# A change to a kernel

A Trainium2 kernel in raw Bass. Each change is traced through the code before it is run; then its result is given, and at the end why.

## The inputs

From the reference program:

~~~python
D_MODEL = 1024
BATCH = 1
SEQ = 512
DEPTH = 2
GRID_W = 64
CTX_LEN = 256
D_MIX = D_MODEL
BRANCH_W = D_MIX // 2
A_HEADS = 8
A_QK = BRANCH_W // (2 * A_HEADS)
A_V = 2 * A_QK
CONV_W = 3
C_HEADS = 8
C_HEAD_DIM = BRANCH_W // C_HEADS
NA_KH = 8
NA_KW = 16
D_GROUPS = 8
D_GROUP_W = BRANCH_W // D_GROUPS
Q_BLOCK = 128
ROPE_BASE = 10000.0
EPS = 1e-6
N_EVEN = (DEPTH + 1) // 2
N_ODD = DEPTH // 2
EVEN_IN = 8 * BRANCH_W
ODD_IN = 6 * BRANCH_W
DEPTH_2 = 1
SSD_HEADS = 8
SSD_HEAD_DIM = 64
SSD_D = SSD_HEADS * SSD_HEAD_DIM
SSD_GROUPS = 2
SSD_STATE = 128
SSD_CONV = 4
SSD_CHUNK = 128
SSD_CONV_DIM = SSD_D + 2 * SSD_GROUPS * SSD_STATE
SSD_COLS = SSD_D + SSD_CONV_DIM + SSD_HEADS
RWKV_HEADS = 8
RWKV_HEAD_DIM = 64
RWKV_D = RWKV_HEADS * RWKV_HEAD_DIM
DECAY_LORA = 64
AAA_LORA = 64
GATE_LORA = 128
RWKV_COLS = 3 * RWKV_D + DECAY_LORA + AAA_LORA + GATE_LORA
RWKV_GN_EPS = 64e-5
D_MIX_2 = SSD_D + RWKV_D
D_IN = SSD_COLS + RWKV_COLS
D_FF = 2816
FFN_CONV = 3
NORM_EPS = 1e-6
def setup_inputs(seed=0):
    out = dict(first_inputs(seed))
    for name, value in second_inputs(seed + 1).items():
        if name != "x":
            out[name + "_2"] = value
    return out
def setup_inputs(seed=0):
    import zlib
    import numpy as np
    out = dict(_drawn_inputs(seed))
    spreads = {}
    factors = {'lam_a': 8.0,
     'rpb_c': 6.343,
     'ssd_conv_b_2': 3.525,
     'ssd_d_2': 3.027,
     'rwkv_w2_2': 8.0,
     'rwkv_a0_2': 4.118,
     'rwkv_k_k_2': 3.667,
     'rwkv_k_a_2': 2.803,
     'rwkv_ln_w_2': 3.634,
     'rwkv_ln_b_2': 8.0,
     'ffn_conv_b_2': 3.793}
    for name, (base, spread) in spreads.items():
        noise = np.random.default_rng([zlib.crc32(name.encode()), seed]).standard_normal(out[name].shape)
        drawn = base * np.exp(spread * noise) if base else spread * noise
        out[name] = __import__('jax').numpy.asarray(drawn.astype(out[name].dtype))
    for name, factor in factors.items():
        out[name] = (out[name] * factor).astype(out[name].dtype)
    return out
~~~

## The kernel

This version passes the check below. Parts that the changes do not touch are left out, as marked.

~~~python
import math
from contextlib import ExitStack
import concourse.bass as bass
import numpy as np
from concourse import mybir
F32 = mybir.dt.float32
F32R = mybir.dt.float32r
ALU = mybir.AluOpType
ACT = mybir.ActivationFunctionType
AX = mybir.AxisListType
P = 128
D = 1024
KD = D // P
S = 512
L = 256
TX = S // P
TC = L // P
NT = TX + TC
ST = S + L
BW = 512
FT = BW // P
EPS = 1e-6
BANK = 512
A_HEADS = 8
A_QK = 32
# ... lines 26 to 40 left out
SSD_HEADS = 8
# ... lines 42 to 46 left out
FF_T = D_FF // P
class Steps:
    def __init__(self, eng, sem, base=0):
        self.eng, self.sem, self.base, self.n = eng, sem, base, 0
    def inc(self, instruction):
        self.n += 1
        instruction.then_inc(self.sem, 1)
        return self.n
    def link(self, instruction):
        self.inc(instruction)
        self.eng.wait_ge(self.sem, self.base + self.n)
# ... lines 58 to 77 left out
def bank(env, b, width=BANK, at=0):
    return env.PS[:, b * BANK + at : b * BANK + at + width]
CW = 256
# ... lines 81 to 83 left out
        self.env, self.prefix, self.offset = env, prefix, offset
# ... lines 85 to 88 left out
class Ring:
    def __init__(self, env, name, source, chunks, parts, ahead=False):
        self.env, self.nc, self.source, self.chunks, self.parts = env, env.nc, source, chunks, parts
        self.hi_done, self.lo_done = env.semaphore(name + "_weights_hi"), env.semaphore(name + "_weights_lo")
# ... lines 93 to 117 left out
    def hi(self, act, i, s, freed=None):
        act.wait_ge(self.env.raw_in[s], self.base[s] + 16 + 16 * i)
        if freed is not None:
            act.wait_ge(*freed)
        self.nc.scalar.copy(self.slot(2 * i + s, s)[:, 0], self.env.raw[s][:]).then_inc(self.hi_done, 1)
    def lo(self, eng, c, s, on=None):
        eng.wait_ge(self.hi_done, c + 1)
        parts = self.slot(c, s)
        (on or self.nc.gpsimd).tensor_tensor(parts[:, 1], self.env.raw[s][:], parts[:, 0].bitcast(F32), ALU.subtract).then_inc(
            self.lo_done, 1)
# ... lines 128 to 133 left out
    def transposed(self, s, f, out, tokens, cols=P):
# ... lines 135 to 137 left out
    def transposed_step(self, s, f, out, tokens, k, cols=P):
# ... lines 139 to 145 left out
        env = self.env
# ... lines 147 to 157 left out
def weight_halves(env, name, offsets, order=(0, 1)):
    wide = [env.at(f"{name}_half{i}", [P, 2, KD, BANK], F32R, offset) for i, offset in enumerate(offsets)]
    return wide, [wide[order[c // 2]][:, :, :, c % 2 * CW : (c % 2 + 1) * CW] for c in range(D // CW)]
def split_hi(env, mix, g, t, tok=None):
    tok = env.tok if tok is None else tok
    return env.nc.scalar.copy(tok[:, 0, g * FT : (g + 1) * FT, t * P : (t + 1) * P], mix[g][:, :, t * P : (t + 1) * P])
def split_lo(env, eng, mix, g, t, tok=None):
    tok = env.tok if tok is None else tok
    cols = slice(t * P, (t + 1) * P)
    hi = tok[:, 0, g * FT : (g + 1) * FT, cols].bitcast(F32)
    return eng.tensor_tensor(tok[:, 1, g * FT : (g + 1) * FT, cols], mix[g][:, :, cols], hi, ALU.subtract)
def stage_out(env, name, streams, mix, ring, wide, next_ring, lead, home_free, junk, first_side=0, split_tiles=1, begun=0):
    nc = env.nc
    jobs = [(x, t, t0 + t, gate, gain, shift) for x, n, t0, gate, gain, shift in streams for t in range(n)]
# ... lines 172 to 174 left out
    lead_chunks, lead_tokens = lead
    sem = lambda n: env.semaphore(f"{name}_{n}")
    mix_hi, mix_lo, product, squared, based, root_ready, gated, added = (
        sem("mix_hi"), sem("mix_lo"), sem("product"), sem("squared"), sem("based"), sem("root"), sem("gated"), sem("added"))
    resquared, reroot, inverse, scaled, turned, affine_done, hi_done, lo_done, step = (
        sem("resquared"), sem("reroot"), sem("inverse"), sem("scaled"), sem("turned"), sem("affine"), sem("hi_done"), sem("lo_done"),
        sem("step"))
    ss = junk[:, D + 2 * P : D + 2 * P + 4 * tiles].rearrange("p (t x) -> p t x", x=4)
    y, diag = junk[:, 0:D], [junk[:, D + j * P : D + (j + 1) * P] for j in range(2)]
    out = lambda i, h=0, n=2: env.PS[:, (2 * (i % 2) + h) * BANK : (2 * (i % 2) + h + n) * BANK]
    back = lambda i: env.PS[:, (4 + 2 * (i % 2)) * BANK : (6 + 2 * (i % 2)) * BANK].rearrange("p (k t) -> p k t", t=P)
# ... lines 186 to 192 stand in the diff
    with nc.Block() as block:
        @block.sync
        def _(sp):
            for s in range(2):
                sp.wait_ge(ring.lo_done, ring.chunks - 1 + s)
# ... lines 198 to 204 stand in the diff
        def _(act):
            def split(i):
                for g in range(groups(i)):
                    split_hi(env, mix, g, jobs[i][2]).then_inc(mix_hi, 1)
            def square(i, h):
                if done[i, h] > 1:
                    act.wait_ge(squared, done[i, h] - 1)
                act.wait_ge(product, done[i, h])
                nc.scalar.activation(
                    y[:, h * BANK : (h + 1) * BANK], out(i, side(i, h), 1), ACT.Square, scale=D**-0.5, accum_out=ss[:, i, h : h + 1]).then_inc(squared, 1)
            def root(i):
                act.wait_ge(squared, done[i, 1])
                act.wait_ge(based, i + 1)
                nc.scalar.activation(ss[:, i, 1:2], ss[:, i, 1:2], ACT.Sqrt, bias=ss[:, i, 0:1]).then_inc(root_ready, 1)
            def norm(i):
                x, t = jobs[i][0:2]
                act.wait_ge(added, i + 1)
                nc.scalar.activation(y, x[:, t, :], ACT.Square, scale=D**-0.5, accum_out=ss[:, i, 2:3]).then_inc(resquared, 1)
                act.wait_ge(resquared, i + 1)
                nc.scalar.activation(ss[:, i, 2:3], ss[:, i, 2:3], ACT.Sqrt, bias=env.eps[:]).then_inc(reroot, 1)
# ... lines 225 to 227 left out
                nc.scalar.activation(diag[i % 2], env.ident[:], ACT.Copy, scale=ss[:, i, 2:3]).then_inc(scaled, 1)
            def hi(i):
                act.wait_ge(affine_done, i + 1)
# ... lines 231 to 239 stand in the diff
                if i == tiles - 2:
                    for s in range(2):
# ... lines 242 to 256 left out
        def _(pe):
            def multiply(i, h, turned_tile=None):
                for c in (half_chunk(i, h), half_chunk(i, h) + 1):
                    pe.wait_ge(ring.lo_done, c + 1)
                if i >= split_tiles:
                    pe.wait_ge(mix_lo, splits(i + 1))
                if h == 0 and i >= 2:
# ... lines 264 to 270 stand in the diff
                    for n, (wp, tp) in enumerate(PASSES):
                        m = nc.tensor.matmul(
                            out(i, side(i, h), 1), env.tok[:, tp, k, cols(i)], wide[side(i, h)][:, wp, k, :], start=step_k == 0 and n == 0, stop=step_k == KD - 1 and n == 2)
# ... lines 274 to 284 left out
            for n in range(2 * lead_chunks):
                c, f = n // 2, n % 2
                if f == 0:
                    pe.wait_ge(next_ring.lo_done, c + 1)
                pe.wait_ge(added, tiles - 1 + c)
                pe.wait_ge(lo_done, lead_tokens // P)
# ... lines 291 to 297 stand in the diff
                            bank(env, n, lead_tokens), next_ring.parts[c][:, wp, k, f * P : (f + 1) * P], env.tok[:, tp, k, 0:lead_tokens],
                            start=k == 0 and i == 0, stop=k == KD - 1 and i == 2)
        @block.vector
        def _(dve):
            st = Steps(dve, step)
            def split(i):
                for g in range(groups(i)):
                    dve.wait_ge(mix_hi, splits(i) + g + 1)
                    split_lo(env, nc.vector, mix, g, jobs[i][2]).then_inc(mix_lo, 1)
            def residual(i):
                x, t, _at, gate = jobs[i][0:4]
                r = ss[:, i, 1:2]
                dve.wait_ge(squared, done[i, 0])
                nc.vector.tensor_scalar(ss[:, i, 0:1], ss[:, i, 0:1], EPS, None, ALU.add).then_inc(based, 1)
                dve.wait_ge(root_ready, i + 1)
                st.link(nc.vector.reciprocal(r, r))
                nc.vector.scalar_tensor_tensor(out(i), out(i), r, gate, ALU.mult, ALU.mult).then_inc(gated, 1)
                dve.wait_ge(gated, i + 1)
                nc.vector.tensor_tensor(x[:, t, :], out(i), x[:, t, :], ALU.add).then_inc(added, 1)
            def invert(i):
                q = ss[:, i, 2:3]
                dve.wait_ge(reroot, i + 1)
                nc.vector.reciprocal(q, q).then_inc(inverse, 1)
            def affine(i):
# ... lines 322 to 324 left out
                if shift is not None:
                    st.link(m)
                    m = nc.vector.tensor_tensor(back(i), back(i), wide_column(shift), ALU.add)
                m.then_inc(affine_done, 1)
            def lo(i):
# ... lines 330 to 338 stand in the diff
                residual(i)
                invert(i)
                residual(i + 1)
                affine(i)
                if i < tiles - 2:
                    lo(i)
                invert(i + 1)
                affine(i + 1)
                if i == tiles - 2:
                    lo(i)
                lo(i + 1)
E_Z, E_G, E_O, E_Q, E_K = range(5)
EVEN_EARLY, EVEN_LATE, EVEN_BEGUN = 8, 6, 2
MOD_FIRST, MOD_LATE, MW = 8, 16, CW // 4
def mod_product(env, b, cond, slot, at=0):
# ... lines 354 to 382 left out
def stage_even_mixer(env, ring, out_ring, wide, pT, vN, taps, homes, mix):
    nc, A = env.nc, env.A
    EARLY, TILES = 2 * EVEN_EARLY, 2 * (EVEN_EARLY + EVEN_LATE)
    GROUP = P // A_QK
# ... lines 387 to 391 left out
    with ExitStack() as ctx:
        sem = lambda n: env.semaphore("even_" + n)
        sb = lambda n, shape: ctx.enter_context(nc.sbuf_tensor("mixer_" + n, shape, F32))
        front = Region(env, "front", homes["turned"])
        cond, npre = front("cond", [P, KD, 32]), front("npre", [P, 2, KD, 2])
        lam, lam_t, lam_s, ss = front("lam", [P, 4, A_QK]), front("lam_t", [P, A_QK]), front("lam_s", [P, 2]), front("ss", [P, NT])
# ... lines 398 to 422 left out
        OT = pT[:, E_O * FT : (E_O + 1) * FT, :]
# ... lines 424 to 432 left out
        lam_dot, lam_exp, step = sem("lam_dot"), sem("lam_exp"), sem("step")
        squares, mean_ready, root_ready, inverse_ready, scaled, scaled_c, turned_in, raw_even, raw_odd = (
# ... lines 435 to 441 left out
        tile_ready, x_out, c_copied, c_multiplied, silu_done, v_ready, v_out = (
            sem("tile_ready"), sem("x_out"), sem("c_copied"), sem("c_multiplied"), sem("silu_done"), sem("v_ready"), sem("v_out"))
        x_ready, c_ready = sem("x_ready"), sem("c_ready")
        stacked, scores_ready = env.even_stacked, [sem(f"scores{m}") for m in range(2)]
        max_ready, exp_done, combined, turned = [sem(f"max{m}") for m in range(2)], [sem(f"exp{m}") for m in range(2)], sem("combined"), sem("turned")
        turned_out, pv_ready, o_out, unit_step = sem("turned_out"), sem("pv"), sem("o_out"), sem("unit_step")
# ... lines 448 to 454 stand in the diff
        jobs = [(s, k) for k in range(KD) for s in streams]
        x_bank = lambda n: bank(env, 6 if n >= EARLY else (6, 5)[n % 2])
        c_bank = lambda n: bank(env, 7 if n >= EARLY else (7, 4)[n % 2], L)
        v_bank = lambda n: bank(env, 6 + n % 2, CW)
        vjobs = [(s, t) for s in range(2) for t in range(NT)]
# ... lines 460 to 470 left out
        chunk = lambda n: n // 2 + (2 if n >= EARLY else 0)
        X_WORK, C_WORK = 6 * KD, 3 * KD
        issued = lambda work: 2 * LED - 1 + work * 2 // 17
        x_after = lambda n: (issued((n - EARLY) * (X_WORK + C_WORK) + X_WORK) - 1) // 2
        c_after = lambda n: (issued((n - EARLY + 1) * (X_WORK + C_WORK)) - 1) // 2
# ... lines 476 to 479 left out
        def x_made(eng, n):
            eng.wait_ge(*((tile_ready, n + 1) if n < EARLY else (x_ready, n - EARLY + 1)))
        def c_made(eng, n):
            eng.wait_ge(*((tile_ready, n + 1) if n < EARLY else (c_ready, n - EARLY + 1)))
# ... lines 484 to 486 left out
        with nc.Block() as block:
            @block.sync
            def _(sp):
                def weights(c):
                    sp.dma_start(env.raw[c % 2][:], A["w_in_even"][c]).then_inc(env.raw_in[c % 2], 16)
                def head(h):
                    if h >= 2:
                        sp.wait_ge(scores_ready[1], NT * (h - 1))
                    if h == GROUP:
                        sp.wait_ge(head_lo_done, 8)
                    lo = [head_lo[j][:, h // GROUP :: 2, :] for j in range(2)]
                    load_even_head(sp, h, [[head_hi[j][:] for j in range(2)], lo], stack, stacked)
                sp.dma_start(cond[:], A["cond"]).then_inc(cond_in, 16)
                sp.dma_start(env.X[:], A["x"].rearrange("(t p) d -> p t d", p=P)).then_inc(x_in, 16)
# ... lines 501 to 548 left out
            def _(pool):
                def lo(j):
                    k = jobs[j][1]
                    pool.wait_ge(hi_done, j + 1)
                    pool.wait_ge(normed_c_odd if k % 2 else normed_c_even, k // 2 + 1)
                    nc.gpsimd.tensor_tensor(job_part(j, 1), job_norm(j), job_part(j, 0).bitcast(F32), ALU.subtract).then_inc(lo_c, 1)
# ... lines 555 to 568 left out
            def _(pe):
# ... lines 570 to 754 left out
                for n in range(2, EARLY):
# ... lines 756 to 760 left out
                    pe.wait_ge(x_out, n - 1)
# ... lines 762 to 765 left out
                    ring.transposed(s, f, (x_bank(n), c_bank(n)), ((0, S), (S, ST))).then_inc(tile_ready, 1)
# ... lines 767 to 769 left out
                for n, (s, t) in enumerate(vjobs):
                    if t == 0:
                        pe.wait_ge(ring.lo_done, EVEN_EARLY + s + 1)
                    if n == 0:
                        pe.wait_ge(x_out, EARLY - 1)
                    elif n == 1:
                        pe.wait_ge(c_multiplied, products(EARLY - 1))
# ... lines 777 to 785 stand in the diff
                    if n == V_LED:
                        pe.wait_ge(late_affine, 2)
                        pe.wait_ge(x_out, EARLY)
                        pe.wait_ge(c_multiplied, products(EARLY))
# ... lines 790 to 793 left out
                for n in range(EARLY, TILES):
# ... lines 795 to 797 left out
                    if n == EARLY:
                        pe.wait_ge(v_out, len(vjobs) - 1)
                    else:
                        pe.wait_ge(x_out, n)
                    for c, out, tokens, ready in ((0, x_bank(n), slice(0, S), x_ready), (1, c_bank(n), slice(S, ST), c_ready)):
                        if c and n == EARLY:
# ... lines 804 to 833 left out
            def _(act):
# ... lines 835 to 840 left out
                act.dma_start(env.subln[:], A["subln"]).then_inc(small_in, 16)
# ... lines 842 to 938 left out
                for n in range(EARLY):
                    if not product(n):
                        copied(n)
                    if n == 3 * FT - 1:
                        act.wait_ge(x_out, n + 1)
# ... lines 944 to 958 left out
                for u in range(LED, UNITS + 2):
# ... lines 960 to 967 left out
                    for n in range(EARLY, TILES):
                        if u == c_after(n):
                            if not product(n):
                                copied(n)
                            if n % 2 and chunk(n) + 2 < ring.chunks:
                                c = chunk(n) + 2
                                ring.hi(act, c // 2, c % 2, (c_ready, n - EARLY + 1))
                        if u == c_after(n) + 1 and product(n):
                            f = n % FT
                            act.wait_ge(c_multiplied, products(n + 1))
                            act.wait_ge(x_out, n + 1)
# ... lines 979 to 986 left out
                out_ring.hi(act, 0, 0)
                act.wait_ge(o_mean, 1)
                nc.scalar.activation(root[:], env.PS[:, T0 : T0 + P], ACT.Sqrt).then_inc(o_root, 1)
                out_ring.hi(act, 0, 1)
                act.wait_ge(x_ready, TILES - EARLY)
                for t in range(EVEN_BEGUN):
                    split_hi(env, mix, 1, t, env.out_tok).then_inc(mixed_hi, 1)
                for n, a in ((TILES - 2, 0), (TILES - 1, FT - 1)):
                    if a:
                        copied(n)
# ... lines 997 to 1002 stand in the diff
                def added(n, b):
                    keep = [*range(8, 12), *range(20, 24)]
                    out = gate_rows[:, keep.index(n) * MW : (keep.index(n) + 1) * MW] if n in keep else mod_row[:, n * MW : (n + 1) * MW]
                    return nc.vector.tensor_tensor(out, bank(env, b, MW), bmod[:, n * MW : (n + 1) * MW], ALU.add)
                def affines(l, b, done):
                    cols = bank(env, b, 4 * MOD_FIRST).rearrange("p (j k r) -> p j k r", j=2, k=KD)
                    nc.vector.scalar_tensor_tensor(env.gain[:, l], cols[:, 1], 1.0, npre[:, l], ALU.add, ALU.mult).then_inc(done, 1)
                    nc.vector.tensor_copy(env.shift[:, l], cols[:, 0]).then_inc(done, 1)
# ... lines 1011 to 1013 left out
                def affine_part(n):
                    cols = bank(env, 2 + n % 2, 4).rearrange("p (k r) -> p k r", r=2)
                    tiles = slice(2 * n % KD, 2 * n % KD + 2)
                    dve.wait_ge(cols_ready, n + 1)
                    if n < MOD_FIRST // 2:
                        m = nc.vector.tensor_copy(env.shift[:, 0, tiles], cols)
                    else:
                        m = nc.vector.scalar_tensor_tensor(env.gain[:, 0, tiles], cols, 1.0, npre[:, 0, tiles], ALU.add, ALU.mult)
# ... lines 1022 to 1029 left out
                def lo(j):
                    dve.wait_ge(hi_done, j + 1)
                    dve.wait_ge(normed_x, jobs[j][1] + 1)
                    nc.vector.tensor_tensor(job_part(j, 1), job_norm(j), job_part(j, 0).bitcast(F32), ALU.subtract).then_inc(lo_x, 1)
# ... lines 1034 to 1042 left out
                dve.wait_ge(step, st.n)
                dve.wait_ge(squares, NT // 2)
                nc.vector.tensor_scalar(ss[:], ss[:], 1.0 / D, EPS, ALU.mult, ALU.add).then_inc(mean_ready, 1)
# ... lines 1046 to 1052 left out
                nc.vector.reciprocal(ss[:], ss[:]).then_inc(inverse_ready, 1)
                dve.wait_ge(inverse_ready, 1)
                for x, t, at in each[:TX]:
                    nc.vector.tensor_scalar(xs[:, at, :], x[:, t, :], ss[:, at : at + 1], None, ALU.mult).then_inc(scaled, 1)
# ... lines 1057 to 1139 left out
                def maximum(u, m):
                    _, _, n, _ = unit(u)
                    dve.wait_ge(scores_ready[m], u + 1)
                    nc.vector.tensor_reduce(neg_max[:, m : m + 1], score(m, n), AX.X, ALU.max, negate=True).then_inc(max_ready[m], 1)
# ... lines 1144 to 1154 left out
                def gate_row(i):
# ... lines 1156 to 1159 left out
                    nc.vector.tensor_tensor(env.gate[g], rows, env.gate[source], ALU.mult).then_inc(rows_read, 1)
# ... lines 1161 to 1167 left out
                for n in range(EARLY):
# ... lines 1169 to 1175 left out
                    if n >= EARLY - 2:
                        for i in (2 * (n - EARLY + 2), 2 * (n - EARLY + 2) + 1):
                            head_rest(i, 0)
                for n, (s, t) in enumerate(vjobs):
                    if n == 2:
# ... lines 1181 to 1187 stand in the diff
                        unit_steps(n - V_LED)
                for u in range(LED, UNITS + 1):
                    unit_steps(u)
                    if u - 1 in SPLITS:
                        head_rest(SPLITS.index(u - 1), 1)
                    for n in range(EARLY, TILES):
# ... lines 1194 to 1200 left out
                def normed_head(f):
                    dve.wait_ge(spread_ready, f + 1)
                    for j, (a, b) in enumerate(((0, S), (S, ST))):
                        m = nc.vector.tensor_tensor(OT[:, f, a:b], bank(env, spread_banks[f] + j, b - a), OT[:, f, a:b], ALU.mult)
                    m.then_inc(o_normed, 1)
                def gate_head(f):
# ... lines 1207 to 1213 stand in the diff
                dve.wait_ge(pv_ready, PAIRS)
                nc.vector.memset(head_mean[:], 0.0).then_inc(mean_made, 1)
# ... lines 1216 to 1221 left out
                x_evacuated(TILES - 1)
                for f in range(FT):
                    normed_head(f)
                for f in range(FT - 1):
                    gate_head(f)
# ... lines 1227 to 1232 stand in the diff
        sb = lambda scope, name, shape: scope.enter_context(nc.sbuf_tensor("even_" + name, shape, F32))
        pT_at = nc.sbuf_base
        group = 4 * FT * ST
        pT, vN = sb(layer, "pT", [P, 5 * FT, ST]), sb(layer, "v", [P, NT, BW])
        ring = Ring(env, "even", A["w_in_even"], 8 * BW // CW, env.operands("even", ST), ahead=True)
# ... lines 1238 to 1242 left out
        wide, chunks = weight_halves(env, "out0", (env.parts_at, pT_at + E_Q * group), (1, 0))
        out_ring = Ring(env, "out0", A["w_out"][0], D // CW, chunks, ahead=True)
        env.out_tok = env.at("out0_token_parts", [P, 2, KD, ST], F32R, env.tok_at)
        mix = [pT[:, g * FT : (g + 1) * FT, :] for g in (E_G, E_Z)]
        stage_even_mixer(env, ring, out_ring, wide, pT, vN, taps, homes, mix)
        env.tok = env.out_tok
        env.ring = Ring(env, "odd", A["w_in_odd"], sum(ODD_CHUNKS) + 4, env.chunk_parts("odd"), ahead=True)
# ... lines 1250 to 1256 stand in the diff
def stage_odd_proj(env, ring, pT, kT, vN, uN, tables, v_kept):
    nc = env.nc
    ONLY_X, KEYS = ODD_CHUNKS
    with ExitStack() as ctx:
        sem = lambda name: env.semaphore("odd_" + name)
        tile_ready, x_out, c_out, n_ready, n_out = sem("tile_ready"), sem("x_out"), sem("c_out"), sem("natural_ready"), sem("natural_out")
        tables_in, kept_in, grouped_in = sem("tables_in"), sem("kept_in"), sem("grouped_in")
        x_bank, c_bank = lambda j: bank(env, j % 4), lambda j: bank(env, 4 + j, L)
        jobs = [(ONLY_X + KEYS + s, vN, t) for s in range(2) for t in range(NT)]
        jobs += [(ONLY_X + KEYS + 2 + s, uN, t) for s in range(2) for t in range(TX)]
        with nc.Block() as block:
            @block.sync
            def _(sp):
                ring.load_rest(sp)
                sp.wait_ge(n_out, 2 * NT)
# ... lines 1272 to 1277 left out
                for first, tile, n in ((0, 0, TX), (NA_GROUP * ROWS, NT, NA_SEAMS)):
                    rows = v_kept[first : first + n * P].rearrange("(t p) d -> p t d", p=P)
                    sp.dma_start(vN[:, tile : tile + n, :], rows).then_inc(grouped_in, 16)
                sp.wait_ge(n_ready, 2 * NT + TX)
# ... lines 1282 to 1287 left out
                ring.all_lo(pool, 1)
            @block.tensor
            def _(pe):
# ... lines 1291 to 1302 stand in the diff
                            pe.wait_ge(ring.lo_done, 2 * i + j // 2 + 1)
                        pe.wait_ge(x_out, 4 * i + j - 3)
                        ring.transposed(j // 2, j % 2, (x_bank(j),), ((0, S),)).then_inc(tile_ready, 1)
                for j in range(2 * KEYS):
                    n = 2 * ONLY_X + j
                    tile(j // 2, j % 2, n, n - 3, (x_bank(j), c_bank(j)), ((0, S), (S, ST)))
                for n, (c, _, t) in enumerate(jobs):
                    if t == 0:
                        pe.wait_ge(ring.lo_done, c + 1)
                    if n < 4:
                        pe.wait_ge(x_out, 2 * (ONLY_X + KEYS) + n - 3)
# ... lines 1314 to 1317 left out
            def _(act):
                with act.Fori(0, (ONLY_X + KEYS) // 2) as i:
                    for s in range(2):
                        ring.hi(act, i + 1, s, (tile_ready, 4 * i + 2 * s + 2))
                for j in range(2 * KEYS):
                    act.wait_ge(tile_ready, 2 * ONLY_X + j + 1)
                    nc.scalar.copy(kT[:, j, S:ST], c_bank(j)).then_inc(c_out, 1)
                for s in range(2):
                    ring.hi(act, (ONLY_X + KEYS) // 2 + 1, s, (n_ready, NT * (s + 1)))
            @block.vector
            def _(dve):
                grouped = lambda v: v.rearrange("p (g r c) -> p g r c", r=ROWS, c=NA_GROUP)
                for j in range(FT):
                    dve.wait_ge(tile_ready, j + 1)
                    nc.vector.tensor_copy(grouped(pT[:, j, :]), groups_first(x_bank(j))).then_inc(x_out, 1)
                with dve.Fori(1, ONLY_X // 2) as i:
                    for j in range(4):
                        dve.wait_ge(tile_ready, 4 * i + j + 1)
                        out = pT[:, bass.ds(4 * i + j, 1), :].rearrange("p a t -> p (a t)")
                        nc.vector.tensor_copy(out, x_bank(j)).then_inc(x_out, 1)
                for j in range(2 * KEYS):
                    dve.wait_ge(tile_ready, 2 * ONLY_X + j + 1)
                    nc.vector.tensor_copy(grouped(kT[:, j, 0:S]), groups_first(x_bank(j))).then_inc(x_out, 1)
# ... lines 1341 to 1358 left out
        sem = lambda name: env.semaphore("ff_" + name)
# ... lines 1360 to 1429 left out
def stage_neighbourhood(env, pT, kT, vN, parts, stacks, bias, scored, ring, mix):
# ... lines 1431 to 1436 left out
    with ExitStack() as ctx:
        sem = lambda name: env.semaphore("na_" + name)
        sb = lambda name, shape: ctx.enter_context(nc.sbuf_tensor("na_" + name, shape, F32))
# ... lines 1440 to 1446 left out
        mixed_hi = sem("mixed_hi")
        head_of = lambda u: 2 * (u // (2 * TX)) + u % 2
        query = lambda u: u // 2 % TX
        cols = lambda t: slice(t * P, (t + 1) * P)
        arrived = lambda p: (env.odd_stacked, more_stacked)[p % 2]
        scores_bank, turned_bank, out_bank = lambda u: bank(env, u % 4), lambda u: bank(env, 4 + u % 2), lambda n: (6 + n % 2) * BANK
        with nc.Block() as block:
# ... lines 1454 to 1538 left out
            def _(dve):
                st = Steps(dve, dve_step)
# ... lines 1541 to 1575 left out
def layer_odd(env):
    nc, A = env.nc, env.A
    with ExitStack() as layer:
        sb = lambda name, shape: layer.enter_context(nc.sbuf_tensor("odd_" + name, shape, F32))
        pT = sb("pT", [P, 3 * FT, S])
# ... lines 1581 to 1598 left out
        wide, chunks = weight_halves(env, "out1", (weights_at, kT_at))
        ring = Ring(env, "out1", A["w_out"][1], D // CW, chunks, ahead=True)
# ... lines 1601 to 1604 left out
        mix = [pT[:, g * FT : (g + 1) * FT, :] for g in (O_GN, O_GD)]
        stage_neighbourhood(env, pT, kT, vN, parts, (stacks, more), bias, scored, ring, mix)
        env.ring = Ring(env, "sec", A["w_in_2"], sum(SECOND_CHUNKS), env.chunk_parts("sec2"), ahead=True)
# ... lines 1608 to 1611 left out
RW_TILES = 14
# ... lines 1613 to 1615 left out
TH = TX * SSD_HEADS
HD = 64
MASKED = 1e30
def stage_second(env, ring, pT, mix, pT_at, rest_at, early, dt_consts, feature_consts, loads, W):
# ... lines 1620 to 1622 left out
    with ExitStack() as ctx:
        sem = lambda name: env.semaphore("sec_" + name)
        sb = lambda name, shape, dtype=F32: ctx.enter_context(nc.sbuf_tensor("sec_" + name, shape, dtype))
# ... lines 1626 to 1634 left out
        acs_rows, keep, ss, outside = sb("acs_rows", [TH, P]), sb("keep", [P, RW_TILES]), sb("ss", [P, TX, 2]), sb("outside", [P, P])
        tile_ready, tile_out, z_ready, z_out, based = sem("tile_ready"), sem("tile_out"), sem("z_ready"), sem("z_out"), sem("based")
# ... lines 1637 to 1639 left out
        cum_ready, acs_ready, cum_act, rows_turned, rows_out, step, act_step = (
# ... lines 1641 to 1643 left out
        diag_ready, new_ready, state_ready, kept_ready, y_done, squared, root_ready, inverse, normed, turned, final = (
# ... lines 1645 to 1659 left out
        wide = lambda v, t: v[:, heads(t)].unsqueeze(2).to_broadcast([P, SSD_HEADS, HD])
# ... lines 1661 to 1667 left out
        gate = lambda t: mix[:, 0:FT, tok(t)]
        with nc.Block() as block:
# ... lines 1670 to 1704 left out
            def _(pe):
# ... lines 1706 to 1713 left out
                def tile(j):
                    c = j // 2 if j < CONV else (j - Z) // 2 + 2
                    if j % 2 == 0:
                        pe.wait_ge(ring.lo_done, c + 1)
                    bank_free(j)
                    ring.transposed(c % 2, j % 2, (bank(env, spot(j)),), ((0, S),)).then_inc(tile_ready, 1)
# ... lines 1720 to 1778 left out
                def first_group(t):
                    pe.wait_ge(diff_ready, 2 * t + 1)
                    rows(2 * t + 1)
                    if t:
# ... lines 1783 to 1785 left out
                        for q in range(2):
                            cols = slice(q * 2 * P, (q + 1) * 2 * P)
                            nc.tensor.matmul(bank(env, 7, 2 * P, q * 2 * P), conv[:, T_C + q, tok(t)], state[:, cols], start=True, stop=True)
                    diagonal(2 * t)
                def second_group(t):
                    diagonal(2 * t + 1).then_inc(diag_ready, 1)
                    if t < TX - 1:
                        for q in range(2):
                            cols = slice(q * 2 * P, (q + 1) * 2 * P)
# ... lines 1795 to 1864 left out
            def _(act):
                st = Steps(act, act_step)
# ... lines 1867 to 1979 left out
            def _(dve):
                st = Steps(dve, step)
# ... lines 1982 to 2153 left out
    banks = env.PS[:, first_bank * BANK : (first_bank + TX) * BANK].rearrange("p (j x) -> p j x", x=BANK)
# ... lines 2155 to 2159 left out
    sem = lambda name: env.semaphore("rwf_" + name)
# ... lines 2161 to 2223 left out
def squared_tile(env, G, y, t):
    cols = slice(t * P, (t + 1) * P)
# ... lines 2226 to 2230 left out
def mixed_lo(env, mixed, i):
    hi = mixed_part(env, 0, i).bitcast(F32)
# ... lines 2233 to 2241 left out
def stage_out_rest(env, x, gate, gain, mix, ring, wide, next_ring, junk):
    nc = env.nc
    sem = lambda n: env.semaphore(f"out2_{n}")
    mix_hi, mix_lo, product, squared, based, root_ready, gated, added = (
        sem("mix_hi"), sem("mix_lo"), sem("product"), sem("squared"), sem("based"), sem("root"), sem("gated"), sem("added"))
    resquared, reroot, inverse, scaled, turned, affine_done, hi_done, lo_done, step = (
        sem("resquared"), sem("reroot"), sem("inverse"), sem("scaled"), sem("turned"), sem("affine"), sem("hi_done"), sem("lo_done"),
        sem("step"))
    ss = junk[:, D + 2 * P : D + 2 * P + 4 * TX].rearrange("p (t x) -> p t x", x=4)
# ... lines 2251 to 2253 left out
    cols = lambda i: slice(i * P, (i + 1) * P)
# ... lines 2255 to 2257 left out
    with nc.Block() as block:
# ... lines 2259 to 2292 left out
            def hi(i):
                act.wait_ge(affine_done, i + 1)
                nc.scalar.copy(part(0, i), back(i)).then_inc(hi_done, 1)
# ... lines 2296 to 2349 left out
        def _(dve):
            st = Steps(dve, step)
# ... lines 2352 to 2373 left out
            def lo(i):
                dve.wait_ge(affine_done, i + 1)
                dve.wait_ge(hi_done, i + 1)
                nc.vector.tensor_tensor(part(1, i), back(i), part(0, i).bitcast(F32), ALU.subtract).then_inc(lo_done, 1)
# ... lines 2378 to 2399 left out
def stage_rwkv_core(env, pT, W, G, mixed, y, ring, wide, loads):
    nc, C2 = env.nc, env.C2
    PAIRS = 2 * TX
    with ExitStack() as ctx:
        sem = lambda name: env.semaphore("rwc_" + name)
        product, masked = sem("product"), sem("masked")
        first, t1_out, second, x_out, flipped, xt_out, xt_done = ([sem(f"{n}{b}") for b in range(2)] for n in (
# ... lines 2407 to 2410 left out
        mixed_hi, last_mixed, consts_in = sem("mixed_hi"), sem("last_mixed"), sem("consts_in")
# ... lines 2412 to 2677 left out
def stage_rwkv_post(env, pT, W, G, y, mixed, ring, wide):
    nc, C2 = env.nc, env.C2
    old = env.retired(ring)
    with ExitStack() as ctx:
        sem = lambda name: env.semaphore("rwp_" + name)
        var = ctx.enter_context(nc.sbuf_tensor("rwp_var", [P, P], F32))
        squared, sums_ready, var_ready, root_ready, inverse_ready, spread_ready, normed, weighted, mixed_done = (
            sem("squared"), sem("sums"), sem("var"), sem("root"), sem("inverse"), sem("spread"), sem("normed"), sem("weighted"), sem("mixed_done"))
# ... lines 2686 to 2740 left out
def stage_ffn_up(env, ring, down_ring, fT, yb, taps, conv_b):
    nc, A = env.nc, env.A
    with ExitStack() as ctx:
        sem = lambda name: env.semaphore("ffu_" + name)
        ready, based, conv_done, gated, product_done, hi_done, lo_done, step = (
            sem("ready"), sem("based"), sem("conv"), sem("gated"), sem("product"), sem("f_hi"), sem("f_lo"), sem("step"))
        LOOPS = FF_T // 2
        col = lambda n: bass.ds(n, 1)
        f_part = lambda part, n: fT[:, part, col(n), :].rearrange("p a t -> p (a t)")
        with nc.Block() as block:
# ... lines 2751 to 2805 left out
            def _(dve):
                dve.sem_inc(conv_done, 2)
                dve.sem_inc(lo_done, 2)
                with dve.Fori(0, LOOPS) as i:
                    st = Steps(dve, step, 4 * i)
# ... lines 2811 to 2829 left out
def down_tile(env, ring, fT, c, t, by_half=False):
# ... lines 2831 to 2840 left out
def stage_ffn_down(env, ring, fT, gate, Y, store):
    nc, A = env.nc, env.A
    with ExitStack() as ctx:
        sem = lambda name: env.semaphore("ffd_" + name)
        ss = ctx.enter_context(nc.sbuf_tensor("ffd_ss", [P, TX, 2], F32))
        multiplied, half_ready, squared, mean_ready, root_ready, updated, half_updated, step = (
            sem("multiplied"), sem("half_ready"), sem("squared"), sem("mean"), sem("root"), sem("updated"), sem("half_updated"), sem("step"))
        LOOPS, LAST = FF_T // 4, TX - 1
        CHUNKS_DOWN = FF_T // 2
        total = lambda t: env.PS[:, 2 * t * BANK : (2 * t + 2) * BANK]
        cols = lambda h: slice(h * BANK, (h + 1) * BANK)
        with nc.Block() as block:
            @block.sync
            def _(sp):
# ... lines 2855 to 2858 left out
                for h in range(2):
                    sp.wait_ge(half_updated, h + 1)
# ... lines 2861 to 2865 left out
            def _(pe):
# ... lines 2867 to 2879 left out
                down_tile(env, ring, fT, CHUNKS_DOWN - 1, LAST, lambda m: m.then_inc(half_ready, 1)).then_inc(half_ready, 1)
            @block.scalar
            def _(act):
# ... lines 2883 to 2886 left out
                def root(t):
                    act.wait_ge(mean_ready, t + 1)
                    r = ss[:, t, 1:2] if t == LAST else ss[:, t, 0:1]
                    nc.scalar.activation(r, r, ACT.Sqrt, bias=ss[:, t, 0:1] if t == LAST else 0.0).then_inc(root_ready, 1)
                for t in range(LAST):
                    act.wait_ge(multiplied, CHUNKS_DOWN - 1 + t)
                    if t >= 2:
                        act.wait_ge(updated, t - 1)
                    nc.scalar.activation(Y[:, t % 2, :], total(t), ACT.Square, scale=D**-0.5, accum_out=ss[:, t, 0:1]).then_inc(squared, 1)
                    root(t)
                act.wait_ge(updated, LAST - 1)
                for h in range(2):
                    act.wait_ge(half_ready, h + 1)
                    nc.scalar.activation(
                        Y[:, LAST % 2, cols(h)], bank(env, 2 * LAST + h), ACT.Square, scale=D**-0.5, accum_out=ss[:, LAST, h : h + 1]).then_inc(squared, 1)
                act.wait_ge(squared, TX + 1)
                root(LAST)
            @block.vector
            def _(dve):
                st = Steps(dve, step)
                for t in range(LAST):
                    s = ss[:, t, 0:1]
                    dve.wait_ge(squared, t + 1)
                    nc.vector.tensor_scalar(s, s, EPS, None, ALU.add).then_inc(mean_ready, 1)
                    dve.wait_ge(root_ready, t + 1)
                    st.link(nc.vector.reciprocal(s, s))
# ... lines 2913 to 2926 stand in the diff
    "head": [P, FT, 32], "spread": [P, FT, P],
    "lora": [P, BW], "g2": [P, BW], "ssd_taps": [P, 8, 4], "ssd_conv_b": [P, 8], "mu": [P, RW_TILES],
    "w0": [P, FT], "a0": [P, FT], "k_k": [P, FT], "k_a": [P, FT], "r_k": [P, FT, P], "ssd_norm": [P, FT],
    "dt_bias": [P, TH], "a_log": [P, TH], "ssd_d": [P, BW], "ln_w": [P, FT], "ln_b": [P, FT],
}
def layer_second(env):
    nc, A = env.nc, env.A
    with ExitStack() as block2:
        top = nc.sbuf_base
        with ExitStack() as mixers:
            sb = lambda name, shape: mixers.enter_context(nc.sbuf_tensor("mix_" + name, shape, F32))
            post_mix = sb("post_mix", [P, D])
            mix_at = nc.sbuf_base
            mix = sb("mix", [P, KD, S])
            pT_at = nc.sbuf_base
            pT = sb("pT", [P, 22, S])
# ... lines 2943 to 2947 left out
            EARLY, DT = ("mu", "ssd_taps", "ssd_conv_b"), ("a_log", "upto", "dt_bias", "ones")
            FEATURES = "lora", "reset", "k_k", "w0", "a0", "k_a", "head", "spread"
            loads = const(["ssd_d", "ssd_norm"]) + const(n for n in env.C2 if n not in EARLY + DT + FEATURES + ("ssd_d", "ssd_norm"))
# ... lines 2951 to 2961 left out
            wide, chunks = weight_halves(env, "out2", (env.tok_at + 8 * KD * S, pT_at))
# ... lines 2963 to 2975 left out
def build_program(nc, A, out):
    env = Env()
    env.nc, env.A = nc, A
    env.stage_semaphores = []
    with ExitStack() as ctx:
        sb = lambda name, shape: ctx.enter_context(nc.sbuf_tensor(name, shape, F32))
        env.PS = ctx.enter_context(nc.psum_tensor("banks", [P, 8 * BANK], F32))
        x_at = -(-nc.sbuf_base // 32) * 32
        env.X = sb("resid_x", [P, TX, D])
        env.ident = sb("identity", [P, P])
        env.gain = sb("gain", [P, 2, KD, 2])
        env.shift = sb("shift", [P, 2, KD, 2])
        env.neg_lam = sb("neg_lam", [P, 1])
        env.subln = sb("subln_col", [P, 1])
        env.eps = sb("eps", [P, 1])
        env.pre2, env.pre_ffn = sb("pre_mix", [P, KD]), sb("pre_ffn", [P, KD])
        env.raw_at = nc.sbuf_base
        env.raw = [sb(f"weight_chunk{s}", [P, KD, CW]) for s in range(2)]
        env.raw_in = [ctx.enter_context(nc.semaphore(f"weight_chunk_in{s}")) for s in range(2)]
        env.raw_count = [0, 0]
        env.even_stacked = [ctx.enter_context(nc.semaphore(f"even_stacked{s}")) for s in range(2)]
        env.bias_in = ctx.enter_context(nc.semaphore("na_bias_in"))
        env.odd_stacked = [ctx.enter_context(nc.semaphore(f"odd_stacked{s}")) for s in range(2)]
        env.tok_at = nc.sbuf_base
        sb("operand_home", [P, 2 * KD * ST + 4 * KD * CW])
        env.parts_at = env.tok_at + 8 * KD * ST
# ... lines 3002 to 3013 left out
        env.store = store
# ... lines 3015 to 3103 left out
def host_arrays(I):
# ... lines 3105 to 3117 left out
    a["subln"] = np.ascontiguousarray(np.tile(I["subln_a"][0], 2)[:, None])
# ... lines 3119 to 3131 left out
def kernel(**inputs):
# ... lines 3133 to 3137 left out
    A = {k[3:]: nc.dram_tensor(k, v.shape, mybir.dt.from_np(v.dtype), kind="ExternalInput").ap() for k, v in arrays.items()}
    A["v_kept"] = nc.dram_tensor("v_kept", (S, BW), F32, kind="Internal").ap()
# ... lines 3140 to 3143 left out
~~~

## The check

Each version is built for the chip and then run in the instruction-level simulator with its race detector on. The run must end, and the outputs must be finite and agree with the reference within bounds. A version can fail by a data race, a semaphore race, a deadlock, NaN or inf, wrong values, a read of memory that it has not written, or a refusal by the build. The simulator fills memory that was never written with NaN and refuses most reads of bytes that still belong to an earlier tile.

## Change 1, to the kernel above

~~~diff
--- before.py
+++ after.py
@@ -186,7 +186,7 @@
     side = lambda i, h: h ^ (first_side if i < 2 else 0)
     half_chunk = lambda i, h: 2 * (side(i, h) ^ first_side)
     cols = lambda i: slice(jobs[i][2] * P, (jobs[i][2] + 1) * P)
-    groups = lambda i: 1 if i < split_tiles else 2
+    groups = lambda i: 0 if i < begun else 1 if i < split_tiles else 2
     splits = lambda i: sum(groups(j) for j in range(i))
     part = lambda p, i: env.tok[:, p, :, cols(i)]
     wide_column = lambda v: v.unsqueeze(2).to_broadcast([P, KD, P])
@@ -198,7 +198,8 @@
                 sp.dma_start(env.raw[s][:], next_ring.source[s]).then_inc(env.raw_in[s], 16)
         @block.gpsimd
         def _(pool):
-            ring.lo(pool, 2, 0)
+            if not begun:
+                ring.lo(pool, 2, 0)
             for s in range(2):
                 next_ring.lo(pool, s, s)
         @block.scalar
@@ -231,9 +232,11 @@
                 nc.scalar.copy(part(0, i), back(i)).then_inc(hi_done, 1)
             split(0)
             split(1)
-            ring.hi(act, 1, 0)
+            if not begun:
+                ring.hi(act, 1, 0)
             split(2)
-            ring.hi(act, 1, 1)
+            if not begun:
+                ring.hi(act, 1, 1)
             for i in range(3, tiles):
                 split(i)
             for i in range(0, tiles, 2):
@@ -264,7 +267,7 @@
                     pe.wait_ge(added, i - 1)
                 for step_k in range(FT if h == 0 and i < begun else 0, KD):
                     k = step_k if i >= split_tiles else (step_k + FT) % KD
-                    if i < split_tiles and step_k == FT:
+                    if begun <= i < split_tiles and step_k == FT:
                         pe.wait_ge(mix_lo, splits(i + 1))
                     if step_k == FT and turned_tile is not None:
                         turn(turned_tile)
@@ -291,7 +294,7 @@
                 for k in range(KD):
                     if (n, k) == (0, FT):
                         turn(tiles - 2)
-                    if (n, k) == (lead_chunks, 2):
+                    if (n, k) == (1 if begun else lead_chunks, 2):
                         turn(tiles - 1)
                     for i, (wp, tp) in enumerate(PASSES):
                         nc.tensor.matmul(
@@ -330,9 +333,12 @@
                 dve.wait_ge(affine_done, i + 1)
                 dve.wait_ge(hi_done, i + 1)
                 nc.vector.tensor_tensor(part(1, i), back(i), part(0, i).bitcast(F32), ALU.subtract).then_inc(lo_done, 1)
+            if begun:
+                for c in (2, 3):
+                    ring.lo(dve, c, c % 2, nc.vector)
             for i in range(tiles):
                 split(i)
-                if i == 1:
+                if i == 1 and not begun:
                     dve.wait_ge(ring.lo_done, 3)
                     ring.lo(dve, 3, 1, nc.vector)
             for i in range(0, tiles, 2):
@@ -448,7 +454,7 @@
         squared, mean_made, bias_made, o_mean, o_root, inverted, spread_ready, o_normed, mixed_hi, x_back = (
             sem("squared"), sem("mean_made"), sem("bias_made"), sem("o_mean"), sem("o_root"), sem("inverted"), sem("spread"), sem("o_normed"),
             sem("mixed_hi"), sem("x_back"))
-        mixed_lo = sem("mixed_lo")
+        mixed_lo, head_done = sem("mixed_lo"), sem("head_done")
         SMALL = 16 * 7
         streams = [(env.X, TX, 0, 0), (env.CX, TC, TX, 1)]
         each = [(x, t, t0 + t) for x, n, t0, _r in streams for t in range(n)]
@@ -777,9 +783,9 @@
                     else:
                         pe.wait_ge(v_out, n - 1)
                     ring.natural(s, t, v_bank(n)).then_inc(v_ready, 1)
-                    if n == 0:
+                    if n == 1:
                         late_mod(MOD_LATE - 1)
-                    if n == 1:
+                    if n == 2:
                         pe.wait_ge(late_added, MOD_LATE)
                         pe.wait_ge(rope_done, 2 * FT)
                         mod_columns(env, 2, mod_row, range(12, 20)).then_inc(late_cols, 1)
@@ -997,6 +1003,12 @@
                     act.wait_ge(x_out, n + 1)
                     act.wait_ge(c_copied, copies(n + 1))
                     gated(a, FT - 1 if a == 0 else FT)
+                act.wait_ge(c_ready, TILES - 2 - EARLY)
+                for s in range(2):
+                    out_ring.hi(act, 1, s)
+                act.wait_ge(head_done, FT)
+                for t in range(EVEN_BEGUN):
+                    split_hi(env, mix, 0, t, env.out_tok).then_inc(mixed_hi, 1)
             @block.vector
             def _(dve):
                 st = Steps(dve, step)
@@ -1181,7 +1193,7 @@
                         dve.wait_ge(late_cols, 1)
                         affines(1, 2, late_affine)
                     dve.wait_ge(v_ready, n + 1)
-                    if n == 0:
+                    if n == 1:
                         late_sum(MOD_LATE - 1)
                     nc.vector.tensor_copy(vN[:, t, s * CW : (s + 1) * CW], v_bank(n)).then_inc(v_out, 1)
                     if V_LED <= n < V_LED + LED:
@@ -1207,7 +1219,7 @@
                     gate = pT[:, E_G * FT + f, :]
                     dve.wait_ge(silu_done, 2 if f < FT - 1 else 3)
                     dve.wait_ge(o_normed, f + 1)
-                    nc.vector.scalar_tensor_tensor(gate, OT[:, f, :], env.subln[:], gate, ALU.mult, ALU.mult).then_inc(step, 1)
+                    nc.vector.scalar_tensor_tensor(gate, OT[:, f, :], env.subln[:], gate, ALU.mult, ALU.mult).then_inc(head_done, 1)
                 dve.wait_ge(exp_done[0], UNITS)
                 dve.wait_ge(unit_step, us.n)
                 nc.vector.scalar_tensor_tensor(sum_zero[:], sum_zero[:], EPS, sum_zero[:], ALU.mult, ALU.mult).then_inc(bias_made, 1)
@@ -1227,6 +1239,10 @@
                 gate_row(1)
                 gate_row(2)
                 gate_head(FT - 1)
+                dve.wait_ge(head_done, FT)
+                for t in range(EVEN_BEGUN):
+                    dve.wait_ge(mixed_hi, EVEN_BEGUN + t + 1)
+                    split_lo(env, nc.vector, mix, 0, t, env.out_tok)
 def layer_even(env):
     nc, A = env.nc, env.A
     with ExitStack() as layer:
@@ -1250,7 +1266,7 @@
         norm = lambda r: (env.gain[:, 1, :, r], env.shift[:, 1, :, r])
         stage_out(
             env, "out0", [(env.X, TX, 0, env.gate[0], *norm(0)), (env.CX, TC, TX, env.gate[1], *norm(1))],
-            mix, out_ring, wide, env.ring, (1, S), 2 * NT - 2, pT[:, E_O * FT : (E_O + 1) * FT, :].rearrange("p f t -> p (f t)"), 1,
+            mix, out_ring, wide, env.ring, (2, S), 2 * NT - 2, pT[:, E_O * FT : (E_O + 1) * FT, :].rearrange("p f t -> p (f t)"), 1,
             EVEN_BEGUN, EVEN_BEGUN)
 O_Q, O_GN, O_GD = range(3)
 ODD_CHUNKS = 6, 2
@@ -1291,12 +1307,9 @@
                 def tile(s, f, n, free, out, tokens):
                     if f == 0:
                         pe.wait_ge(ring.lo_done, n // 2 + 1)
-                    if free is not None:
-                        pe.wait_ge(x_out, free)
+                    pe.wait_ge(x_out, free)
                     ring.transposed(s, f, out, tokens).then_inc(tile_ready, 1)
-                pe.sem_inc(tile_ready, 2)
-                for j in (2, 3):
-                    tile(j // 2, j % 2, j, None, (x_bank(j),), ((0, S),))
+                pe.sem_inc(tile_ready, 4)
                 with pe.Fori(1, ONLY_X // 2) as i:
                     for j in range(4):
                         if j % 2 == 0:
@@ -2913,14 +2926,18 @@
                     st.link(nc.vector.scalar_tensor_tensor(Y[:, t % 2, :], total(t), s, gate, ALU.mult, ALU.mult))
                     nc.vector.tensor_tensor(env.X[:, t, :], env.X[:, t, :], Y[:, t % 2, :], ALU.add).then_inc(updated, 1)
                 s = ss[:, LAST, 1:2]
-                dve.wait_ge(squared, LAST + 1)
-                nc.vector.tensor_scalar(ss[:, LAST, 0:1], ss[:, LAST, 0:1], EPS, None, ALU.add).then_inc(mean_ready, 1)
+                dve.wait_ge(updated, LAST)
+                for h in range(2):
+                    dve.wait_ge(half_ready, h + 1)
+                    st.inc(nc.vector.tensor_tensor(Y[:, 1 - LAST % 2, cols(h)], bank(env, 2 * LAST + h), gate[:, cols(h)], ALU.mult))
+                    if h == 0:
+                        dve.wait_ge(squared, LAST + 1)
+                        nc.vector.tensor_scalar(ss[:, LAST, 0:1], ss[:, LAST, 0:1], EPS, None, ALU.add).then_inc(mean_ready, 1)
                 dve.wait_ge(root_ready, TX)
                 st.link(nc.vector.reciprocal(s, s))
                 for h in range(2):
-                    x, y = env.X[:, LAST, cols(h)], Y[:, LAST % 2, cols(h)]
-                    st.link(nc.vector.scalar_tensor_tensor(y, bank(env, 2 * LAST + h), s, gate[:, cols(h)], ALU.mult, ALU.mult))
-                    nc.vector.tensor_tensor(x, x, y, ALU.add).then_inc(half_updated, 1)
+                    x, y = env.X[:, LAST, cols(h)], Y[:, 1 - LAST % 2, cols(h)]
+                    nc.vector.scalar_tensor_tensor(x, y, s, x, ALU.mult, ALU.add).then_inc(half_updated, 1)
 ROWS2 = ("dt_bias", "a_log", "ssd_d")
 SHAPES2 = {
     "upto": [P, P], "ones": [P, P], "centre": [P, P], "reset": [P, S], "masks": [P, 5, HD], "level": [P, LEVELS, HD], "eye": [P, HD],
~~~

### Trace

1. Hunks in order.
 - `groups`: 0 for `i < begun`. It feeds `splits`, `mix_hi` and `mix_lo`.
 - Pool: `ring.lo(pool, 2, 0)` dropped when begun.
 - ACT: `ring.hi(act, 1, 0/1)` dropped when begun.
 - PE `multiply`: the `mix_lo` wait at `step_k == FT` now needs `begun <= i`.
 - PE lead: `turn(tiles - 1)` sits at `(1, 2)` when begun.
 - DVE: chunks 2 and 3 lo move to its start.
 - Even mixer: new `head_done`; late mod product and columns move one V tile later; ACT gains `out_ring.hi(act, 1, s)` and group-0 `split_hi`; `gate_head` increments `head_done`, not `step`; DVE gains group-0 `split_lo`.
 - `layer_even`: lead `(1, S)` becomes `(2, S)`.
 - Odd projection: tiles 2 and 3 removed, `sem_inc(tile_ready, 4)`.
 - FFN down: the last tile is multiplied by `gate` into `Y[:, 0]` early, then scaled and added.

2. Split counts. `EVEN_BEGUN` = 2 serves as both `split_tiles` and `begun`. `groups` is 0, 0, 2, 2, 2, 2 and `splits(3)` = 2. ACT issues nothing for tiles 0 and 1. For tile 2 DVE waits `mix_hi` 1 and 2, and PE waits `mix_lo` at 2. Tiles 0 and 1 need their operands from the mixer instead, taken up in step 5.

3. Does the moved `out_ring.hi(act, 1, s)` overwrite live operands? `weight_halves` has order (1, 0), so chunks 2 and 3 go to `wide[0]` at `parts_at`, shape [P, 2, 8, 512]. The region holds 4·8·256 floats, 32 KiB, as two 16 KiB chunk slots. `hi` writes part 0 only, the first 16 KiB. With slots laid out in order, that is the slot of even chunks, last of them chunk 14 (`chunk(24)` = 12 + 2, and tile 25 too). `act.wait_ge(c_ready, TILES - 2 - EARLY)` is 28 - 2 - 16 = 10, so tiles 16 to 25 are finished. The x half of each tile is issued before its c half, and the Trainium skill says matmuls complete in program order. Chunk 15 in the second 16 KiB is untouched by `hi`. `lo` writes that half only in the next stage. The wait closes this.

4. Are raw chunks 2 and 3 loaded? `hi` waits `raw_in` at base + 32. The old stage had the same waits, and its printed `sp` loads only `next_ring.source`, so the loads were issued earlier, in left-out lines. In the next stage DVE runs `ring.lo` for c = 2, 3, with `hi_done` 3 and 4 already met; `lo_done` becomes 3 then 4. `sp.wait_ge(ring.lo_done, ring.chunks - 1 + s)` is 3 and 4, so each raw buffer is reloaded after its last reader. Removing the pool call leaves four lo increments in total.

5. Group-0 split. `gate_head` writes `pT[:, E_G * FT + f, :]`, which is `mix[0]`. Four calls bring `head_done` to 4, and ACT waits for `FT` = 4. `split_hi` writes `out_tok[:, 0, 0:4, 0:256]`; ACT has already waited `x_ready` 12, so PE no longer needs x-token operands. The c half of tile 27 uses tokens 512 up. `mixed_hi` was 2 after group 1, becomes 3 and 4, and DVE waits `EVEN_BEGUN + t + 1` = 3, 4. DVE also waits its own `head_done` before reading. Can this cycle? `gate_head(3)` waits `silu_done` 3, which ACT's final `gated` call precedes in ACT's stream; ACT then waits `head_done`, and DVE waits `mixed_hi` after. No cycle. The final `split_lo` has no increment, and its reader is PE in the following Block. That handover rests on the Block boundary, as does the old `gate_head` result that ACT split in the next stage; the boundary's code is not printed, so this stays a small residual doubt.

6. Late modulation. PE: n = 1 issues `natural`, then `late_mod(15)`; DVE at n = 1 waits `v_ready` 2, sums, copies. PE at n = 2 waits `v_out` 1, issues `natural`, waits `late_added` 16, and writes columns to bank 2. DVE at n = 2 waits `late_cols` 1 before `v_ready` 3. Each wait is fed by an earlier instruction on the other side. The bank of `late_mod` is left out.

7. Lead of two chunks: n = 0 to 3 writes banks 0 to 3. Tile 4 uses banks 0 and 1, tile 5 banks 2 and 3. `added` must reach `tiles - 1 + c` = 5 for n = 0, 1 and 6 for n = 2, 3. `turn(5)` at (1, 2) is where the old `lead_chunks` = 1 put it, and it writes banks 6 and 7. `next_ring.lo_done` 2 comes from pool's loop over both s. In the odd stage DVE reads banks 0 to 3 for `tile_ready` 1 to 4, all four credited by `sem_inc`. The first loop tile waits `x_out` 4 + 0 - 3 = 1 for bank 0. Stores and counts match.

8. FFN down, arithmetic and SBUF. `LAST` = 3. DVE writes `Y[:, 0]`, last used by tile 2; `dve.wait_ge(updated, LAST)` orders that. ACT writes `Y[:, 1]`. `st.inc` twice, then `st.link(reciprocal)` waits for all three, so both products and the reciprocal are visible. The final form is y·s + x, the same value. `squared` reaches 5 for ACT's `squared, TX + 1`, and `mean_ready` reaches 4. No deadlock: ACT's squares wait only on `half_ready`.

9. FFN down, PSUM. ACT does `act.wait_ge(half_ready, h + 1)` and then squares `bank(env, 2 * LAST + h)`, banks 6 and 7. DVE now does `dve.wait_ge(half_ready, h + 1)` and then `tensor_tensor(..., bank(env, 2 * LAST + h), gate...)`. Is there an order between these two reads of bank 6? ACT signals `squared` after its read, but DVE waits `squared, LAST + 1` only after issuing its own h = 0 multiply. DVE's signal from that multiply is `step`, which ACT's printed code does not wait on. For h = 1, DVE's wait covers ACT's first square only, while both engines read bank 7 on `half_ready` 2. Nothing orders them.

10. The old code waited `root_ready, TX` before touching these banks, which came after ACT's `squared, TX + 1`; that order is gone. The Trainium skill's PSUM page says two different engines on one bank and quadrant at once collide, ScalarE read with VectorE read included, and the data can come back wrong. Both operands cover all 128 partitions, so every quadrant is shared. Both engines are released by the same increment, so overlap is the expected schedule, unless DVE is still at tile 2 when the half becomes ready.

11. Weighing. Ring, split, lead and odd-stage changes close on their waits. The open fault is the concurrent ACT and DVE read of banks 6 and 7 in the last FFN tile. A checker that counts only conflicts involving a write would let it through, and values would then be right; a checker that follows the bank rule reports it. The forecast is a PSUM bank conflict there.

Verdict before the run: it fails with a data race (chance of passing: 46 in 100).

### Result

The version failed with a data race.

~~~text
PsumBankConflict: PSUM bank conflict (core 0): DVE READ(banks) and the earlier Activation READ(banks) both use PSUM bank 6, partitions 0-31, and nothing orders them: the earlier instruction is Activation instruction #826 and engine DVE is only synchronized with Activation instructions through #825.
Prior Instruction I-14907 : ACT Activation wait:S[ffd_half_ready]>=1 out=[dt.float32@ffn_conv_13696_set+1024:[[2048, 128], [1, 512]], dt.float32@ffd_ss_set+6:[[8, 128], [1, 1]]] in=[dt.float32@banks_set+3072:[[4096, 128], [1, 512]], 0, 0.03125, 0] func=ActivationFunctionType.Square  update:S[ffd_squared]++1
Current Instruction I-14941 : DVE TensorTensor wait:S[ffd_half_ready]>=1 out=[dt.float32@ffn_conv_13696_set:[[2048, 128], [1, 512]]] in=[dt.float32@banks_set+3072:[[4096, 128], [1, 512]], dt.float32@b2_post_ffn_9450_set:[[1024, 128], [1, 512]]] op=AluOpType.mult  update:S[ffd_step]++1
~~~

## Trying a fix

Steps 9 and 10 found this fault. Activation's Square, I-14907, and DVE's TensorTensor, I-14941, both wait only on `ffd_half_ready` >= 1 and read bank 6; bank 7 has the same gap. Each DVE multiply must wait for the `squared` count of its own half: 4, then 5.

~~~diff
--- before.py
+++ after.py
@@ -2930,7 +2930,7 @@
                 for h in range(2):
                     dve.wait_ge(half_ready, h + 1)
+                    dve.wait_ge(squared, LAST + 1 + h)
                     st.inc(nc.vector.tensor_tensor(Y[:, 1 - LAST % 2, cols(h)], bank(env, 2 * LAST + h), gate[:, cols(h)], ALU.mult))
                     if h == 0:
-                        dve.wait_ge(squared, LAST + 1)
                         nc.vector.tensor_scalar(ss[:, LAST, 0:1], ss[:, LAST, 0:1], EPS, None, ALU.add).then_inc(mean_ready, 1)
                 dve.wait_ge(root_ready, TX)
~~~

Three earlier squares make `squared` 3, so 4 and 5 mark the reads of banks 6 and 7 as finished before DVE reads them. Neither square waits on DVE's new multiplies, so no cycle arises, and `mean_ready` still reaches 4 after the wait for 4. The products still precede `root_ready`. The run got as far as the last FFN tile, so the earlier hunks raised no race; what remains is wrong values, checked only at the end. Chance of passing: 90 in 100.

The patched version passed the check.

The run confirms that the order cures the fault in the simulator; the patched version was not run on a chip. The `half_ready` wait is now redundant. Each product gives up its overlap with the square of its own bank. "The products still precede `root_ready`" is inexact: the second precedes only DVE's wait on it. "Both wait only on `ffd_half_ready`" omits earlier `updated` waits, which do not order these reads. "What remains is wrong values" says too little: the failed run had stopped before the rest of the last tile, so a race there was still possible.

## Why change 1 failed

The deciding rule is on the Trainium skill's PSUM page, and the check enforces it: two engines that use one bank and quadrant need an order, even when both only read. Before the change, DVE's wait on `root_ready` gave that order, because ACT issues that root only after both squares. On a chip, overlapping ScalarE and VectorE reads of one bank and quadrant raise `PSUM_COLLISION` and can return wrong data.

The trace in hindsight. Step 9 decided it, and step 10 names the order that was lost.

One sentence of step 8 is inexact: ACT's last squares do not wait "only on `half_ready`", since `act.wait_ge(updated, LAST - 1)` stands before their loop. DVE makes that increment at tile 1, ahead of its own last-tile waits, so step 8's finding of no deadlock holds. Its "the same value" holds only up to rounding: the old code multiplied by the scale before `gate`, and the new code multiplies by `gate` first. Step 11's doubt, whether a checker "that counts only conflicts involving a write" would pass it, is settled: read against read is reported.

Step 5's residual doubt about the Block handover is settled for the simulator by the patched version, which keeps those lines. Step 3 assumed the slot layout, step 4 rested on left-out loads, and step 6 left the bank of `late_mod` open; the pass shows no fault there but does not test those hunks alone.

To carry over. When one engine's access to PSUM is moved earlier, check for each bank and quadrant that waits on completion order it against every other engine's access there, in either direction. Reads count too, and one producer's semaphore that releases two engines gives no order between them.
